# Two-layer network of attention, gated recurrence, MLP and latent attention with pooling

A Trainium2 kernel in Tile, and a series of changes to it. Each change is traced through the code, then its result is given.

The kernel keeps activations feature-major in 128 x 1024 pages taken from tagged Tile pools, mainly `pg` with 30 slots, `tp` with 8 and `ld` with 2. Most products split each operand into a high and a low F32R part and sum three matmuls per tile in PSUM; ScalarE and VectorE evacuate PSUM and, with GpSimd, scale and split, and SP issues the DMAs. Python generators such as `positions`, `proj_q`, `pool_branch` and `mla_proj` are advanced with `run`, so that their instructions are traced between the matmuls of other phases. Tile orders every access to a tile by its recorded reads and writes, and a slot passes on when all accessors of its former tile are done. The second block computes pooled branches and latent attention, with masks in `mkd` and a `causal` flag derived from the position input.

## The inputs

The reference program's inputs, by name, type and shape:

~~~text
x: float32 [1, 1024, 1024]
rel_bias: float32 [32, 8]
hgrn_lb: float32 [1, 512]
ln_mix_g: float32 [1, 1024]
w_in: float32 [1, 1024, 7748]
q_norm_g: float32 [1, 64]
k_norm_g: float32 [1, 64]
hgrn_norm_g: float32 [1, 128]
conv_w: float32 [1, 3, 512]
w_up_attn: float32 [1, 512, 1024]
w_up_hgrn: float32 [1, 512, 1024]
w_up_conv: float32 [1, 512, 1024]
w_out: float32 [1, 1024, 1024]
ln_mlp_g: float32 [1, 1024]
w_mlp_up: float32 [1, 1024, 4096]
w_mlp_down: float32 [1, 4096, 1024]
positions_2: int32 [1, 1024]
w_in_2: float32 [1024, 2368]
q_norm_g_2: float32 [512]
w_uq_2: float32 [512, 768]
kv_norm_g_2: float32 [256]
w_ukv_2: float32 [256, 1024]
pool_w_2: float32 [4, 128, 128]
pool_scale_2: float32 [512]
w_out_2: float32 [1024, 1024]
ln_g_2: float32 [1, 1024]
ln_b_2: float32 [1, 1024]
~~~

## The kernel

This version passes the check below. Parts that the changes do not touch are left out, as marked.

~~~python
from contextlib import ExitStack
from itertools import chain, cycle, zip_longest
import numpy as np
import concourse.bass as bass
from concourse import mybir
from concourse._compat import with_exitstack
F32 = mybir.dt.float32
F32R = mybir.dt.float32r
BF16 = mybir.dt.bfloat16
I32 = mybir.dt.int32
U8 = mybir.dt.uint8
I8 = mybir.dt.int8
ACTF = mybir.ActivationFunctionType
ALU = mybir.AluOpType
AX = mybir.AxisListType
PSUM = bass.MemoryType.PSUM
DRAM = bass.MemoryType.DRAM
T = 1024
D = 1024
NB = 8
EPS = 1e-6
NEG = -1.0e30
NPAGE = 30
NTEMP = 8
TEMPS = frozenset("""junk rl vr iwT mx cc u y th jk eq cs xc lvi thg zt zm e l1 hi E eG kd kdT S sq oh vt p PT ws pl
    jd sg2 pi pf ang sinT cosT ph plo ti mt rt sw knr woH woL""".split())
TC = {"schedule_with_timeline_sim": True, "auto_bufs": True}
LOWEST = -1.0e38
VEC_ROWS = (
# ... lines 30 to 32 left out
VCOL = {}
# ... lines 34 to 37 left out
NVEC = _n
def shape_constants():
# ... lines 40 to 47 left out
    inv = np.tile(inv.astype(np.float32), 4)[:, None]
# ... lines 49 to 64 left out
def tile_net(ctx: ExitStack, tc, a, out):
    nc = tc.nc
    PE, ACT, DVE, POOL, SP = nc.tensor, nc.scalar, nc.vector, nc.gpsimd, nc.sync
    const = ctx.enter_context(tc.tile_pool(name="const", bufs=1))
    pgp = ctx.enter_context(tc.tile_pool(name="pg", bufs=NPAGE))
    tpp = ctx.enter_context(tc.tile_pool(name="tp", bufs=NTEMP))
    wrp = ctx.enter_context(tc.tile_pool(name="wr", bufs=2))
    wsp = ctx.enter_context(tc.tile_pool(name="ws", bufs=2))
    wfp = ctx.enter_context(tc.tile_pool(name="wf", bufs=5))
    smp = ctx.enter_context(tc.tile_pool(name="sm", bufs=10))
    fmp = ctx.enter_context(tc.tile_pool(name="fm", bufs=3, space=PSUM))
    spp = ctx.enter_context(tc.tile_pool(name="sp", bufs=4, space=PSUM))
    pyp = ctx.enter_context(tc.tile_pool(name="py", bufs=1, space=PSUM))
    ldp = ctx.enter_context(tc.tile_pool(name="ld", bufs=2))
    qlp = ctx.enter_context(tc.tile_pool(name="ql", bufs=3))
    stp = ctx.enter_context(tc.tile_pool(name="st", bufs=2))
    drp = ctx.enter_context(tc.tile_pool(name="dr", bufs=1, space=DRAM))
    uid = [0]
    def nm(s):
        uid[0] += 1
        return f"{s}_{uid[0]}"
    def page(dt=F32, s="pg"):
        shape = [128, 4096 if dt == I8 else 2048 if dt == BF16 else 1024]
        if s in TEMPS:
            return tpp.tile(shape, dt, tag="tp", name=nm(s))
        return pgp.tile(shape, dt, tag="pg", name=nm(s))
    def pg_page(dt=F32, s="pg"):
        return pgp.tile([128, 1024], dt, tag="pg", name=nm(s))
    def tp_page(dt=F32, s="tp"):
        return tpp.tile([128, 1024], dt, tag="tp", name=nm(s))
    def load(src, s="ld", rows=128, cols=1024):
        t = ldp.tile([128, 1024], F32, tag="ld", name=nm(s))
        SP.dma_start(out=t[0:rows, 0:cols], in_=src)
        return t
    def stage(s="st", dt=F32):
        return stp.tile([128, 1024], dt, tag="st", name=nm(s))
    def small(n, dt=F32):
        return smp.tile([128, n], dt, tag=f"sm{n}", name=nm("sml"))
    def sps():
        return spp.tile([128, 512], F32, tag="sp", name=nm("sp"))
    def dram(shape, s):
        return drp.tile(shape, F32, tag=s, name=s)
    def run(g, n=1):
        for _ in range(n):
            if next(g, 1) == 1:
                return
    def act(out, in_, func=ACTF.Copy, **kw):
        return ACT.activation(out=out, in_=in_, func=func, **kw)
    def f(ap):
        return ap.bitcast(F32)
    def load_raw(w, c0, n, kt, r0=0, home=None):
        raw = home(s="wr") if home else wrp.tile([128, 1024], F32, tag="wr", name=nm("wr"))
        v = raw[:, 0:kt * n].rearrange("p (k c) -> p k c", k=kt)
        SP.dma_start(out=v, in_=w[r0:r0 + kt * 128, c0:c0 + n].rearrange("(k p) c -> p k c", p=128))
        return v
    CP = const.tile([128, 1024], F32, name="CP")
    CF = CP[:, 0:280]
    SP.dma_start(out=CF[:, :a["c_f32"].shape[1]], in_=a["c_f32"])
    g0 = const.tile([8, 128], F32, name="g0")
# ... lines 124 to 143 left out
    VEC = CP[:, 856:856 + NVEC]
    def vcol(name, i=0):
        return VEC[:, VCOL[name] + i:VCOL[name] + i + 1]
    gps = sps()
    PE.transpose(out=gps[:, 0:8], in_=g0, identity=ident[0:8, 0:8])
    VEC0 = const.tile([128, 8], F32, name="VEC0")
    DVE.tensor_copy(out=VEC0, in_=gps[:, 0:8])
    def split(src, H, L, scale=None):
        if scale is None:
            act(H, src)
            DVE.tensor_tensor(out=L, in0=src, in1=f(H), op=ALU.subtract)
        else:
            act(H, src, scale=scale)
            DVE.scalar_tensor_tensor(out=L, in0=src, scalar=scale, in1=f(H), op0=ALU.mult, op1=ALU.subtract)
    def split_w(v):
        kt, n = v.shape[1], v.shape[2]
        t = wsp.tile([128, 2, 1024], F32R, tag="ws", name=nm("ws"))
        H, L = (t[:, i, 0:kt * n].rearrange("p (k c) -> p k c", k=kt) for i in range(2))
        act(H, v)
        POOL.tensor_tensor(out=L, in0=v, in1=f(H), op=ALU.subtract)
        return H, L
    def wtiles(w, c0, c1, kt, r0=0, first=None):
        rc = 1024 // kt
        for cr in range(c0, c1, rc):
            n = min(rc, c1 - cr)
            H, L = split_w(first if first is not None and cr == c0 else load_raw(w, cr, n, kt, r0))
            for cm in range(0, n, 128):
                w_ = min(128, n - cm)
                yield (H[:, :, cm:cm + w_], L[:, :, cm:cm + w_])
    def fm(WW, XX):
        H, L = WW
        M = H.shape[2]
        kt = len(XX)
        for n in range(2):
            cs = slice(n * 512, (n + 1) * 512)
            ps = fmp.tile([128, 512], F32, tag="fm", name=nm("fm"))
            for k in range(kt):
                XH, XL = XX[k]
                for i, (w_, x_) in enumerate(((H, XH), (H, XL), (L, XH))):
                    PE.matmul(ps[0:M], w_[:, k, :], x_[:, cs], start=(k == 0 and i == 0), stop=(k == kt - 1 and i == 2))
            yield ps, cs
    def split_w2(v):
        kt = v.shape[1]
        W = wsp.tile([128, 2, 1024], F32R, tag="ws", name=nm("ws"))[:, 0, 0:kt * 128].rearrange("p (k c) -> p k c", k=kt)
        split(v, W[:, :, 0:64], W[:, :, 64:128])
        return W
    def fm2(W, XX):
        kt = len(XX)
        for n in range(2):
            cs = slice(n * 512, (n + 1) * 512)
            ps = fmp.tile([128, 512], F32, tag="fm", name=nm("fm"))
            for k in range(kt):
                PE.matmul(ps, W[:, k, :], XX[k][0][:, cs], start=k == 0, stop=k == kt - 1)
                if k < kt - 1:
                    PE.matmul(ps[0:64], W[:, k, 0:64], XX[k][1][:, cs], start=False, stop=False)
                if k == kt - 2:
                    PE.matmul(ps[0:64], W[:, k + 1, 0:64], XX[k + 1][1][:, cs], start=False, stop=False)
            yield ps, cs
    def rsqrt_small(dst, src, n, scale, eps=EPS):
        t = small(n)
        DVE.tensor_scalar(out=t[:, 0:n], in0=src, scalar1=scale, scalar2=eps, op0=ALU.mult, op1=ALU.add)
        POOL.tensor_tensor(out=dst, in0=t[:, 0:n], in1=nhalf[:, 0:n], op=ALU.pow)
    def ssq_tok(sq, ps, col, rhs, start=True, stop=True, g=1):
        for i in range(NB):
            PE.matmul(ps[:, col(i):col(i) + g], sq[:, i * 128:(i + 1) * 128], rhs[:, 0:g], start=start, stop=stop)
    def transposes(n0, n1, src):
        ps = sps()
        for i in range(n0, n1):
            t = src(i)
            PE.transpose(out=ps[:, (i - n0) * 128:(i - n0 + 1) * 128], in_=t, identity=ident[0:t.shape[0], 0:t.shape[0]])
        return ps[:, 0:(n1 - n0) * 128]
    def bcast_tok(src_col, reps, use):
        def rows(i):
            s = src_col(i)
            G = s.shape[1]
            b = smp.tile([128, 128], F32, tag="bc", name=nm("bc"), bufs=3)
# ... lines 220 to 224 left out
    HALF = (slice(0, 512), slice(512, 1024))
    last = [None]
    def half(s, home=None):
        return (home or page)(s=s)[:, 0:512]
    def x_forms(ev, od, home, put, late=False):
        e0, e1, o0, o1 = ev[:, HALF[0]], ev[:, HALF[1]], od[:, HALF[0]], od[:, HALF[1]]
        def diff(x_, y_):
            t = half("xt", home) if late else qlp.tile([128, 1024], F32, tag="ql", name=nm("xt"))[:, 0:512]
            DVE.tensor_tensor(out=t, in0=x_, in1=y_, op=ALU.subtract)
            return t
        def form(p, src):
            t = home(F32R, "xf").rearrange("p (a c) -> p a c", a=2)
            split(src, t[:, 0], t[:, 1])
            put(p, (t[:, 0], t[:, 1]))
# ... lines 239 to 253 left out
    def w_forms(raw, kt):
        (a11, a12), (a21, a22) = ((r[:, 0:kt:2], r[:, 1:kt:2]) for r in raw)
        def diff(x_, y_, op=ALU.subtract):
            t = qlp.tile([128, 1024], F32, tag="ql", name=nm("sf"))[:, 0:512][:, 0:kt * 64].rearrange("p (k c) -> p k c", c=128)
            DVE.tensor_tensor(out=t, in0=x_, in1=y_, op=op)
            return t
        def parts(src):
            t = wfp.tile([128, 2, 512], F32R, tag="wf", name=nm("wf"))
            H, L = (t[:, i, 0:kt * 64].rearrange("p (k c) -> p k c", c=128) for i in range(2))
            act(H, src)
            POOL.tensor_tensor(out=L, in0=src, in1=f(H), op=ALU.subtract)
            return H, L
# ... lines 266 to 274 left out
    def products(wf, XF, use, between=None, to=None, fill=iter(())):
        J = len(XF[0])
        held = []
        def prod(p):
            H, L = next(wf)
            ps = fmp.tile([128, 512], F32, tag="fm", name=nm("fm"))
            for j in range(J):
                XH, XL = XF[p][j]
# ... lines 283 to 289 left out
        def plus(dst, ps, add):
            DVE.tensor_tensor(out=dst, in0=add, in1=ps, op=ALU.add)
            return dst
# ... lines 293 to 312 left out
    ss0 = const.tile([128, 8], F32, name="ss0")
    rs0 = const.tile([128, 8], F32, name="rs0")
# ... lines 315 to 325 left out
    SA = [page(F32R, "qis") for _ in range(4)]
    wgen = wtiles(w_in, 768, 1024, 8, first=w0)
    for j in range(2):
        for ps, cs in fm(next(wgen), hT):
            for e in range(2):
                S = SA[2 * j + e]
# ... lines 332 to 342 left out
    iw = const.tile([128, 8, 4], F32, name="iw")
# ... lines 344 to 347 left out
    vr = ldp.tile([128, 1024], F32, tag="ld", name="vr")
# ... lines 349 to 362 left out
    def score(b):
        W = (b + 1) * 128
# ... lines 365 to 383 left out
    def gate(b, gen, tile_):
        for ps, cs in fm(next(gen), hT):
            act(tile_[:, cs], ps, ACTF.Tanh, scale=0.5)
    def gate_w(b):
        return wtiles(w_in, 4676 + b * D, 4676 + (b + 1) * D, 8)
# ... lines 389 to 395 left out
    def split_pages(pages):
        r = []
        for p_ in pages:
            H, L = page(F32R, "spH"), page(F32R, "spL")
# ... lines 400 to 403 left out
    def search():
        groups = {"D": [2, 3, 4, 5], "A": [6, 7]}
        thr, cnt, msk = {}, {}, {}
        for gname, bl in groups.items():
            n = len(bl)
            thr[gname] = const.tile([128, n], I32, name=f"thr{gname}")
            msk[gname] = const.tile([128, n], I32, name=f"msk{gname}")
            cnt[gname] = const.tile([128, n], F32, name=f"cnt{gname}")
        jda = page(I8, "jd")
        jd, ja = jda[:, 0:1024], jda[:, 1024:2048]
        def count(gname, i, b, ref, op=ALU.is_ge, dst=None):
            W = (b + 1) * 128
# ... lines 416 to 428 left out
        for bit in range(30, -1, -1):
            B = 1 << bit
            B2 = (1 << (bit - 1)) if bit else 0
            yield
            for gname, bl in groups.items():
# ... lines 434 to 436 left out
                for i, b in enumerate(bl):
                    W = (b + 1) * 128
# ... lines 439 to 469 left out
        for gname, bl in groups.items():
            for i, b in enumerate(bl):
                W = (b + 1) * 128
# ... lines 473 to 530 left out
    def gates():
        for b in (0, 1):
            gg = gate_w(b)
            for m in range(NB):
                th = stage("th")
                gate(b, gg, th)
                SP.dma_start(out=gated[b][m], in_=th)
                yield
    def norm_heads(W, vc, qg):
# ... lines 540 to 545 left out
        for i in range(NB):
            PE.matmul(ss[:, 2 * i:2 * i + 2], sq[:, i * 128:(i + 1) * 128], blk2, start=True, stop=True)
        rk = small(16)
        rsqrt_small(rk, ss[:, 0:16], 16, 1.0 / 64)
# ... lines 550 to 552 left out
    gq8 = const.tile([128, 1], F32, name="gq8")
# ... lines 554 to 558 left out
    ps = sps()
    PE.matmul(ps[0:8, 0:384], rb_sb[0:32, :], oh[0:32, 0:384], start=True, stop=True)
    far = small(1)
    DVE.tensor_copy(out=far[0:8], in_=ps[0:8, 127:128])
    tr = stage("tr")
    DVE.tensor_scalar(out=tr[0:8, 0:384], in0=ps[0:8, 0:384], scalar1=far[0:8], scalar2=None, op0=ALU.subtract)
    nbt = dram([8, 128 * 384], "nbt")
    for h in range(8):
        SP.dma_start(out=nbt[h:h + 1].rearrange("o (p j) -> o p j", j=384),
                     in_=tr[h:h + 1, 0:384].unsqueeze(1).to_broadcast([1, 128, 384]))
        nbd.append(nbt[h, 127:127 + 383 * 128].rearrange("(p j) -> p j", j=383)[:, 0:256])
    VS, KK, QQ = [], {}, {}
    def proj_kv():
        ga = wtiles(w_in, 512, 768, 8)
        kn = page(s="kn")
        tail = norm_heads(next(ga), vcol("k_norm_g"), kn)
        run(tail)
        yield
        vt = page(s="vt")
        for ps, cs in fm(next(ga), hT):
            act(vt[:, cs], ps)
        run(tail)
        yield
        run(tail, 9)
        for g in range(2):
            o = 64 * g
            khh, kll = KK[g] = page(F32R, "khh"), page(F32R, "kll")
            act(khh[o:o + 64], kn[o:o + 64])
            act(khh[64 - o:128 - o], kn[o:o + 64])
            DVE.tensor_tensor(out=kll[o:o + 64], in0=kn[o:o + 64], in1=f(khh[o:o + 64]), op=ALU.subtract)
            DVE.tensor_tensor(out=kll[64 - o:128 - o], in0=kn[o:o + 64], in1=f(khh[o:o + 64]), op=ALU.subtract)
        VS.extend(page(F32R, "vhl").rearrange("p (b c) -> p b c", b=8) for g in range(2))
        for n in range(2):
            ps = transposes(4 * n, 4 * n + 4, lambda i: vt[:, i * 128:(i + 1) * 128])
            pv3 = ps.rearrange("p (b g c) -> p b g c", b=4, g=2)
            bs = slice(4 * n, 4 * n + 4)
            for g in range(2):
                act(VS[g][:, bs, 0:64], pv3[:, :, g, :])
                DVE.tensor_tensor(out=VS[g][:, bs, 64:128], in0=pv3[:, :, g, :], in1=f(VS[g][:, bs, 0:64]),
                                  op=ALU.subtract)
    gaq = wtiles(w_in, 0, 512, 8)
    def proj_q(j):
        qn = page(s="qn")
        yield from norm_heads(next(gaq), gq8, qn)
        yield
        QQ[j] = []
        for e in range(2):
            o = 64 * e
            S = page(F32R, "qs")
            act(S[o:o + 64], qn[o:o + 64])
            DVE.tensor_tensor(out=S[64 - o:128 - o], in0=qn[o:o + 64], in1=f(S[o:o + 64]), op=ALU.subtract)
            QQ[j].append(S)
    yad = dram([4, 128, 1024], "yad")
    def unit_a(j, b):
        if b == NB - 1:
            for e in range(2):
                SP.dma_start(out=nb_t[:, e, :], in_=nbd[2 * j + e])
        QS, nb = QQ[j], nb_t
        khh, kll = KK[j // 2]
        W = (b + 1) * 128
        nw = min(W, 256)
        fw = W - nw
        PP = []
        sme = small(2)
        am = amask[b]
        nmk2 = qlp.tile([128, 1024], F32, tag="ql", name=nm("nmk"))[:, 0:512].rearrange("p (e c) -> p e c", e=2)
        POOL.tensor_tensor(out=nmk2[:, :, 0:nw], in0=am[:, fw:W].unsqueeze(1).to_broadcast([128, 2, nw]),
                           in1=nb[:, :, 256 - nw:256], op=ALU.add)
        for e in range(2):
            p_ = page(s="p")
            top = None
            c = min(fw, 512) or W
            for c0, c1 in ((0, c), (c, W)):
                if c0 == c1:
                    continue
                ps = sps()
                for kx, st in ((khh, True), (kll, False)):
                    PE.matmul(ps[:, 0:c1 - c0], QS[e][:, b * 128:(b + 1) * 128], kx[:, c0:c1], start=st, stop=not st)
                for i0, i1, mk in ((c0, min(c1, fw), am), (max(c0, fw), c1, nmk2[:, e])):
                    if i0 >= i1:
                        continue
                    o = 0 if mk is am else fw
                    mn = small(1)
                    DVE.tensor_tensor_reduce(out=p_[:, i0:i1], in0=ps[:, i0 - c0:i1 - c0], in1=mk[:, i0 - o:i1 - o],
                                             scale=-1.0, scalar=3.0e38 if top is None else top, op0=ALU.add,
                                             op1=ALU.min, accum_out=mn)
                    top = mn
            act(p_[:, 0:W], p_[:, 0:W], ACTF.Exp, scale=-1.0, bias=top, accum_out=sme[:, e:e + 1])
            PP.append(p_)
        ri = small(2)
        DVE.reciprocal(out=ri, in_=sme)
        for e in range(2):
            POOL.tensor_scalar(out=PP[e][:, 0:W], in0=PP[e][:, 0:W], scalar1=ri[:, e:e + 1], scalar2=1.0,
                              op0=ALU.mult, op1=ALU.mult)
        return PP
    def unit_b(j, b, PP):
        g = j // 2
        y = smp.tile([128, 128], F32, tag="yb", name=nm("y"), bufs=2)
        py = pyp.tile([128, 256], F32, tag="py", name=nm("py"))
        for s0 in range(0, b + 1, 2):
# ... lines 659 to 665 left out
            PT = stage("PT", F32R).rearrange("p (a b) -> p a b", a=2)
# ... lines 667 to 672 left out
        lo = smp.tile([128, 256], F32, tag="nmk", name=nm("lo"), bufs=2)
# ... lines 674 to 678 left out
    LV = const.tile([128, 7 * 64 + 128], U8, name="LV")
# ... lines 680 to 682 left out
    lb = const.tile([128, 6, 4], F32, name="lb")
# ... lines 684 to 695 left out
    ghalf = const.tile([128, 1], F32, name="ghalf")
# ... lines 697 to 702 left out
    def c8(t):
        return t.rearrange("p (c i) -> p c i", c=8)
# ... lines 705 to 707 left out
    def head_pre(hd):
# ... lines 709 to 724 left out
        G = page(s="G")
# ... lines 726 to 744 left out
    def head_core(hd):
        sg, G, kk, q, iT = hd_in.pop(hd)
        aT = aT2[hd % 2]
        def halves(t, m):
            v = t.rearrange("p (s i) -> p s i", i=2 * m)
            return v[:, :, 0:m], v[:, :, m:2 * m]
        for li, m in enumerate((64, 32, 16, 8, 4, 2)):
            Ga, Gb = halves(G, m)
            E = page(s="E")
# ... lines 754 to 758 left out
            ql = qlp.tile([128, 1024], F32, tag="ql", name=nm("ql"))[:, 0:512]
# ... lines 760 to 762 left out
            if m >= 32:
                EK = qlp.tile([128, 1024], F32, tag="ql", name=nm("ek"))[:, 0:512]
# ... lines 765 to 785 left out
        E = page(s="E")
# ... lines 787 to 819 left out
        S = page(s="S")
# ... lines 821 to 845 left out
        for i in range(NB):
            PE.matmul(ss[:, i:i + 1], sq[:, i * 128:(i + 1) * 128], ones2[:, 0:1], start=True, stop=True)
        rh = small(8)
        rsqrt_small(rh, ss[:, 0:8], 8, 1.0 / 128)
        yield
        DVE.tensor_tensor(out=o_, in0=o_, in1=sg, op=ALU.mult)
        S = (page(F32R, "yH"), page(F32R, "yL")) if hd == 3 else None
        def scaled(rb, cs):
            DVE.tensor_tensor(out=o_[:, cs], in0=o_[:, cs], in1=rb, op=ALU.mult)
            if S:
                split(o_[:, cs], S[0][:, cs], S[1][:, cs])
        bcast_tok(lambda i: rh[:, i:i + 1], 128, scaled)
        if S:
            yhS.append(S)
        else:
            SP.dma_start(out=yhd[hd], in_=o_)
    gts = gates()
    q0 = proj_q(0)
    for _ in proj_kv():
        pass
    for _ in q0:
        run(gts)
    units = [(j, b) for j in range(4) for b in range(NB - 1, -1, -1)]
    PP = [unit_a(*u) for u in units[:2]]
    nxt = iter(())
    for n, (j, b) in enumerate(units):
        if n % 8 == 0:
            nxt = proj_q(j + 1) if j < 3 else head_pre(0)
        run(nxt, 9 if n % 8 == 6 else 1)
        if n + 2 < len(units):
            PP.append(unit_a(*units[n + 2]))
        unit_b(j, b, PP.pop(0))
        if n % 2 and n % 8 != 1:
            run(gts)
    run(nxt, 9)
    run(gts, 99)
    del VS, KK, QQ
    cores = [head_core(hd) for hd in range(4)]
    for hd in range(3):
        nxt = head_pre(hd + 1)
        for n, _ in enumerate(cores[hd]):
            if n < 4:
                run(nxt)
        run(nxt, 9)
    del hT
# ... lines 891 to 923 left out
    for m in range(NB):
        H, L = page(F32R, "mH"), page(F32R, "mL")
# ... lines 926 to 930 left out
    mkd = drp.tile([4, 128, 2048], BF16, tag="mkd", name="mkd")
    def positions():
# ... lines 933 to 939 left out
        MAGIC = 12582912.0
# ... lines 941 to 958 left out
        pr = smp.tile([128, 128], I32, tag="bc", name="pr", bufs=3)
        SP.dma_start(out=pr[0:8, :], in_=pos.rearrange("o (b p) -> (o b) p", b=8))
        p12 = smp.tile([128, 2, 128], I32, tag="nmk", name="p12", bufs=2)
        DVE.tensor_scalar(out=p12[0:8, 0, :], in0=pr[0:8, :], scalar1=-4096, scalar2=None, op0=ALU.bitwise_and)
        DVE.tensor_scalar(out=p12[0:8, 1, :], in0=pr[0:8, :], scalar1=4095, scalar2=None, op0=ALU.bitwise_and)
        p12f = smp.tile([128, 2, 128], F32, tag="nmk", name="p12f", bufs=2)
        DVE.tensor_copy(out=p12f[0:8], in_=p12[0:8])
        pq = const.tile([128, 2, 8], F32, name="pq")
        ps = sps()
        for i in range(2):
            PE.transpose(out=ps[:, 8 * i:8 * i + 8], in_=p12f[0:8, i, :], identity=ident[0:8, 0:8])
        DVE.tensor_copy(out=pq.rearrange("p a b -> p (a b)"), in_=ps[:, 0:16])
        ph, pl_ = page(s="ph"), page(s="plo")
        ti = page(I32, "ti")
# ... lines 973 to 977 left out
        for b in range(NB):
            yield
            if b % 2 == 0:
                mk = stp.tile([128, 2048], BF16, tag="st", name=nm("mk"))
            t = page(s="mt")
            DVE.tensor_scalar(out=t, in0=ph, scalar1=pq[:, 0, b:b + 1], scalar2=None, op0=ALU.subtract)
            DVE.scalar_tensor_tensor(out=t, in0=pl_, scalar=pq[:, 1, b:b + 1], in1=t, op0=ALU.subtract, op1=ALU.add)
            DVE.tensor_scalar(out=mk[:, (b % 2) * 1024:(b % 2 + 1) * 1024], in0=t, scalar1=0.0, scalar2=NEG,
                              op0=ALU.is_gt, op1=ALU.mult)
            if b < NB - 1:
                DVE.tensor_reduce(out=fl[:, b:b + 1], in_=mk[:, (b % 2) * 1024 + (b + 1) * 128:(b % 2 + 1) * 1024],
                                  op=ALU.max, axis=AX.X)
            if b % 2:
                SP.dma_start(out=mkd[b // 2], in_=mk)
        flm = small(1)
        DVE.tensor_reduce(out=flm, in_=fl, op=ALU.max, axis=AX.X)
        ps = sps()
        PE.transpose(out=ps[0:1, 0:128], in_=flm, identity=ident)
        DVE.tensor_reduce(out=flm[0:1], in_=ps[0:1, 0:128], op=ALU.max, axis=AX.X)
        DVE.tensor_scalar(out=causal, in0=flm[0:1], scalar1=-1.0, scalar2=None, op0=ALU.is_lt)
    fl = const.tile([128, 7], F32, name="fl")
    causal = const.tile([1, 1], I32, name="causal")
    ps_ = positions()
    x1d = dram([8, 128, 1024], "x1d")
    XF = [[] for _ in range(7)]
    gw = wtiles(a["w_out"][0], 0, D, 8)
    sa = None
    forms = []
    for m in range(NB):
        xm = x1[m]
        for ps, cs in fm(next(gw), mS):
            DVE.tensor_tensor(out=xm[:, cs], in0=xm[:, cs], in1=ps, op=ALU.add)
        SP.dma_start(out=x1d[m], in_=xm)
        sq = stage("sq")
        act(sq, xm, ACTF.Square)
        if m == 0:
            sa = sq
        else:
            DVE.tensor_tensor(out=sa, in0=sa, in1=sq, op=ALU.add)
# ... lines 1017 to 1024 left out
    def tok_rstd(sa, n):
        ss = sps()
        for i in range(NB):
            PE.matmul(ss[:, i:i + 1], sa[:, i * 128:(i + 1) * 128], ones2[:, 0:1], start=True, stop=True)
        r = const.tile([128, 8], F32, name=nm("rstd"))
        rsqrt_small(r, ss[:, 0:8], 8, 1.0 / n)
        return r
    def spread(r, t):
        bcast_tok(lambda i: r[:, i:i + 1], 128, lambda rb, cs: act(t[:, cs], rb))
        return t
    r2B = ldp.tile([128, 1024], F32, tag="ld", name="r2B")
# ... lines 1036 to 1047 left out
        def use(e, n, c):
            cs = HALF[n]
            DVE.scalar_tensor_tensor(out=t[e][:, cs], in0=c, scalar=0.0, in1=r2B[:, cs], op0=ALU.max, op1=ALU.mult)
# ... lines 1051 to 1058 left out
    def u_load(g):
        r = []
        for i in range(4):
            r.append(page(F32R, "uL"))
            SP.dma_start(out=f(r[i]), in_=ud[4 * g + i])
        return r
    def u_pages(g, raw=None):
        r = []
        for L in raw or u_load(g):
            H = page(F32R, "uH")
# ... lines 1069 to 1072 left out
    NG = 8
# ... lines 1074 to 1082 left out
    XF = [[] for _ in range(7)]
# ... lines 1084 to 1086 left out
    def x2_out(m):
        t = stage("x2o")
        for n in range(2):
            act(t[:, HALF[n]], transposes(4 * n, 4 * n + 4, lambda i: x1[m][:, i * 128:(i + 1) * 128]), scale=alpha)
        SP.dma_start(out=x2d[:, :, m * 128:(m + 1) * 128].rearrange("b p c -> p b c"),
                     in_=t.rearrange("p (b c) -> p b c", b=8))
    for g in range(NG):
        nxt = u_pages(g + 1) if g < NG - 1 else []
        gd = wtiles(a["w_mlp_down"][0], 0, D, 4, r0=512 * g)
        for m in range(NB):
            for ps, cs in fm(next(gd), cur):
                DVE.tensor_tensor(out=x1[m][:, cs], in0=x1[m][:, cs], in1=ps, op=ALU.add)
            if g < NG - 1:
                run(ps_)
            elif m % 2:
                forms.append(x_forms(x1[m - 1], x1[m], tp_page if m == 1 else pg_page, lambda p, t_: XF[p].append(t_),
                                     m > 3))
                if m < 4:
                    run(forms.pop(), 9)
                    x2_out(m - 1)
                    x2_out(m)
        cur = nxt
        if g == NG - 2:
            run(ps_, 99)
    del cur, nxt
    forms = zip_longest(*forms)
    run(forms, 2)
    w2 = a["w_in_2"]
    homes = cycle((None, pg_page))
    def pair_forms(c0, c1):
        home = next(homes)
        return w_forms([load_raw(w2, c, 128, 8, home=home) for c in (c0, c1)], 8)
    def ql_page(s="ql", dt=F32):
        return qlp.tile([128, 1024], dt, tag="ql", name=nm(s))
    def ld_page(s="ld"):
        return ldp.tile([128, 1024], F32, tag="ld", name=nm(s))
    krd = dram([64, 1024], "krd")
    def rotary_key():
        W = split_w2(load_raw(w2, 768, 64, 8, home=ld_page))
        t = stage("krt")
        for n, of in enumerate(((0, 1), (4, 0, 2))):
            ps = fmp.tile([128, 512], F32, tag="fm", name=nm("fm"))
            tiles = [(2 * j + (p in (1, 2)), XF[p][j]) for j in range(4) for p in of]
            for i, (k, X) in enumerate(tiles):
                PE.matmul(ps, W[:, k, :], X[0], start=i == 0, stop=i == len(tiles) - 1)
                if i < len(tiles) - 1:
                    PE.matmul(ps[0:64], W[:, k, 0:64], X[1], start=False, stop=False)
                if i == len(tiles) - 2:
                    k, X = tiles[-1]
                    PE.matmul(ps[0:64], W[:, k, 0:64], X[1], start=False, stop=False)
            act(t[0:64, HALF[n]], ps[64:128])
            DVE.tensor_tensor(out=t[0:64, HALF[n]], in0=t[0:64, HALF[n]], in1=ps[0:64], op=ALU.add)
        sw = stage("krs")
        for o in (0, 32):
            SP.dma_start(out=sw[o:o + 32], in_=t[32 - o:64 - o])
        for t_, i in ((t, 1), (sw, 0)):
            cs = ld_page("cs")
            SP.dma_start(out=cs[0:64], in_=rotd[i, 0:64])
            DVE.tensor_tensor(out=t_[0:64], in0=t_[0:64], in1=cs[0:64], op=ALU.mult)
        DVE.tensor_tensor(out=t[0:64], in0=t[0:64], in1=sw[0:64], op=ALU.add)
        SP.dma_start(out=krd, in_=t[0:64])
    rs_ = {}
    qsc = const.tile([128, 8], F32, name="qsc")
    psc = const.tile([128, 4], F32, name="psc")
# ... lines 1151 to 1157 left out
    LG = {"q": "q_norm_g_2", "kv": "kv_norm_g_2"}
    def silu2(dst, c):
        th = half("th", tp_page)
        act(th, c, ACTF.Tanh, scale=0.5)
        DVE.scalar_tensor_tensor(out=dst, in0=th, scalar=1.0, in1=c, op0=ALU.add, op1=ALU.mult)
    def gate_pair(j, fill):
        t = [stage("ga") for _ in range(2)]
        products(pair_forms(832 + 256 * j, 960 + 256 * j), XF, lambda e, n, c: silu2(t[e][:, HALF[n]], c), fill=fill)
        for e in range(2):
            SP.dma_start(out=gad[2 * j + e], in_=t[e])
    def pool_pair(g, fill=iter(())):
        t = [stage("ug") for _ in range(2)]
        def use(e, n, c):
            if e:
                silu2(t[1][:, HALF[n]], c)
            else:
                act(t[0][:, HALF[n]], c)
        products(pair_forms(1344 + 128 * g, 1856 + 128 * g), XF, use, fill=fill)
        SP.dma_start(out=ud_[g], in_=t[0])
        SP.dma_start(out=sgd[g], in_=t[1])
    def pool_branch(g):
        w = (2, 4, 8, 16)[g]
        u, s_, t = (pg_page(s="po") for _ in range(3))
        SP.dma_start(out=u, in_=ud_[g])
        sg = ld_page("sg")
        SP.dma_start(out=sg, in_=sgd[g])
        src, n = u, 1
        while n < w:
            act(t[:, 0:n], src[:, 0:n])
            DVE.tensor_tensor(out=t[:, n:T], in0=src[:, n:T], in1=src[:, 0:T - n], op=ALU.add)
            src, s_, t = t, t, s_
            n *= 2
            yield
        pl = t
        DVE.scalar_tensor_tensor(out=pl, in0=s_, scalar=1.0 / w, in1=u, op0=ALU.mult, op1=ALU.subtract)
        t = small(16)
        DVE.tensor_tensor(out=t[:, 0:w - 1], in0=s_[:, 0:w - 1], in1=rcnt[:, 0:w - 1], op=ALU.mult)
        DVE.tensor_tensor(out=pl[:, 0:w - 1], in0=t[:, 0:w - 1], in1=u[:, 0:w - 1], op=ALU.subtract)
        yield
        H, L = page(F32R, "plH"), page(F32R, "plL")
        split(pl, H, L)
        raw = smp.tile([128, 128], F32, tag="yb", name=nm("wp"), bufs=2)
        SP.dma_start(out=raw, in_=a["pool_w_2"][g])
        W = smp.tile([128, 2, 128], F32R, tag="nmk", name=nm("wp"), bufs=2)
        split(raw, W[:, 0], W[:, 1])
        yield
        yield
        yb = pl
        for ps, cs in fm((W[:, 0:1, :], W[:, 1:2, :]), [(H, L)]):
            DVE.scalar_tensor_tensor(out=yb[:, cs], in0=ps, scalar=psc[:, g:g + 1], in1=sg[:, cs], op0=ALU.mult,
                                     op1=ALU.mult)
        SP.dma_start(out=ybd[g], in_=yb)
    def lat_pair(p_, sa, fill=iter(()), keep=False):
        fresh = [p_ != 1, p_ != 1]
        if keep:
            S = [(page(F32R, "latH"), page(F32R, "latL")) for _ in range(2)]
            lat["q"] += S
            to = None
        else:
            t = [stage("lat") for _ in range(2)]
            def to(e, n):
                return t[e][:, HALF[n]]
        def use(e, n, c):
            cs = HALF[n]
            if fresh[n]:
                act(sa[:, cs], c, ACTF.Square)
                fresh[n] = False
            else:
                sq = half("sq", tp_page)
                act(sq, c, ACTF.Square)
                POOL.tensor_tensor(out=sa[:, cs], in0=sa[:, cs], in1=sq, op=ALU.add)
            if keep:
                H, L = S[e]
                split(c, H[:, cs], L[:, cs], scale=vcol("q_norm_g_2", 2 * p_ + e))
        products(pair_forms(256 * p_, 256 * p_ + 128), XF, use, to=to, fill=fill)
        if not keep:
            for e in range(2):
                SP.dma_start(out=latd[2 * (p_ // 2) + e], in_=t[e])
    def lat_load(name, n, o, after):
        S = []
        for j in range(n):
            L = page(F32R, "latL")
            with tc.issue_after(after):
                SP.dma_start(out=f(L), in_=latd[o + j])
            H = page(F32R, "latH")
            split(f(L), H, L, scale=vcol(LG[name], j))
            S.append((H, L))
        lat[name] = S + lat[name]
# ... lines 1246 to 1248 left out
    del x1
    rotary_key()
    pool_pair(3)
    pool_pair(2)
    pool_pair(1)
    fill = chain(*(pool_branch(g) for g in (3, 2, 1, 0)))
    pool_pair(0, fill)
    gate_pair(1, fill)
    sa = ld_page("sa")
    lat_pair(2, sa, fill)
    rs_["kv"] = tok_rstd(sa, 256)
    sa = ld_page("sa")
    lat_pair(0, sa, fill)
    after = last[0]
    lat_pair(1, sa, fill, keep=True)
    run(fill, 9)
    del XF
    krH, krL = page(F32R, "krH"), page(F32R, "krL")
    for o in (0, 64):
        SP.dma_start(out=f(krL[o:o + 64]), in_=krd)
    split(f(krL), krH, krL)
    lat_load("kv", 2, 2, after)
    lat_load("q", 2, 0, after)
    rs_["q"] = tok_rstd(sa, 512)
    DVE.tensor_scalar(out=qsc, in0=rs_["q"], scalar1=-(192.0 ** -0.5), scalar2=None, op0=ALU.mult)
    rkvB = spread(rs_["kv"], page(s="rkvB"))
    def rope(W, X, rows):
        t = page(s="rt")
        for ps, cs in fm(W, X):
            act(t[:, cs], ps)
        sw = page(s="sw")
        for o in range(0, rows, 64):
            SP.dma_start(out=sw[o:o + 32], in_=t[o + 32:o + 64])
            SP.dma_start(out=sw[o + 32:o + 64], in_=t[o:o + 32])
        DVE.tensor_tensor(out=t[0:rows], in0=t[0:rows], in1=cosB[0:rows], op=ALU.mult)
        DVE.tensor_tensor(out=sw[0:rows], in0=sw[0:rows], in1=sinB[0:rows], op=ALU.mult)
        DVE.tensor_tensor(out=t[0:rows], in0=t[0:rows], in1=sw[0:rows], op=ALU.add)
        return t
    sinB, cosB = page(s="sinB"), page(s="cosB")
    SP.dma_start(out=sinB, in_=rotd[0])
    SP.dma_start(out=cosB, in_=rotd[1])
    wuq, wukv = a["w_uq_2"], a["w_ukv_2"]
    HD = {}
    def mla_proj(h):
        def home(s):
            if h:
                return page(F32R, s)
            return wfp.tile([128, 1024], F32R, tag="wf", name=nm(s)) if s != "VL" else ql_page(s, F32R)
        gkv = wtiles(wukv, h * 256, h * 256 + 256, 2)
        t = page(s="knr")
        KH, KL = home("KH"), home("KL")
        for ps, cs in fm(next(gkv), lat["kv"]):
            DVE.tensor_tensor(out=t[:, cs], in0=rkvB[:, cs], in1=ps, op=ALU.mult)
            split(t[:, cs], KH[:, cs], KL[:, cs])
        yield
        t = page(s="vt")
        for ps, cs in fm(next(gkv), lat["kv"]):
            DVE.tensor_tensor(out=t[:, cs], in0=rkvB[:, cs], in1=ps, op=ALU.mult)
        VH, VL = home("VH"), home("VL")
        for n in range(2):
            cs = slice(512 * n, 512 * n + 512)
            split(transposes(4 * n, 4 * n + 4, lambda i: t[:, i * 128:(i + 1) * 128]), VH[:, cs], VL[:, cs])
        yield
        QH, QL = home("QH"), home("QL")
        for ps, cs in fm(next(wtiles(wuq, h * 192, h * 192 + 128, 4)), lat["q"]):
            split(ps, QH[:, cs], QL[:, cs])
        HD[h] = (QH, QL, KH, KL, VH, VL)
    first = mla_proj(0)
    run(first, 2)
    QR = []
    for pr_ in range(2):
        raw = wrp.tile([128, 1024], F32, tag="wr", name=nm("wr"))
        rv = raw[:, 0:512].rearrange("p (k e c) -> p k e c", k=4, e=2)
        for e in range(2):
            c = (2 * pr_ + e) * 192 + 128
            SP.dma_start(out=rv[:, :, e, :], in_=wuq[:, c:c + 64].rearrange("(k p) c -> p k c", p=128))
        qr = rope(split_w(raw[:, 0:512].rearrange("p (k c) -> p k c", k=4)), lat["q"], 128)
        for e in range(2):
            o = 64 * e
            S = page(F32R, "qr")
            act(S[o:o + 64], qr[o:o + 64])
            DVE.tensor_tensor(out=S[64 - o:128 - o], in0=qr[o:o + 64], in1=f(S[o:o + 64]), op=ALU.subtract)
            QR.append(S)
    del cosB, sinB
    run(first)
    HD0 = HD.pop(0)
    def rest(causal_):
        ya2 = []
        def widths(c, b):
            W = (b + 1) * 128 if c else T
            return [(o, min(o + 512, W)) for o in range(0, W, 512)]
        def mla_a(c, h, t4):
            QH, QL, KH, KL, VH, VL = HD[h]
            PP = []
            sme = small(2)
            mk = ldp.tile([128, 2048], BF16, tag="ld", name=nm("mk"))
            SP.dma_start(out=mk, in_=mkd[t4])
            for i in range(2):
                b = 2 * t4 + i
                qs = slice(b * 128, (b + 1) * 128)
                p_ = page(s="p")
                mn = small(2)
                ws = widths(c, b)
                for j, (o, e) in enumerate(ws):
                    ps = sps()
                    cs = slice(o, e)
                    for n, (l_, r_) in enumerate(((QH, KH), (QH, KL), (QL, KH), (QR[h], krH), (QR[h], krL))):
                        PE.matmul(ps[:, 0:e - o], l_[:, qs], r_[:, cs], start=(n == 0), stop=(n == 4))
                    DVE.tensor_tensor_reduce(out=p_[:, cs], in0=ps[:, 0:e - o], in1=mk[:, i * 1024 + o:i * 1024 + e],
                                             scale=qsc[:, b:b + 1], scalar=mn[:, j - 1:j] if j else 3.0e38,
                                             op0=ALU.add, op1=ALU.min, accum_out=mn[:, j:j + 1])
                w = slice(0, ws[-1][1])
                act(p_[:, w], p_[:, w], ACTF.Exp, scale=-1.0, bias=mn[:, len(ws) - 1:len(ws)], accum_out=sme[:, i:i + 1])
                PP.append(p_)
            ri = small(2)
            DVE.reciprocal(out=ri, in_=sme)
            for i in range(2):
                w = slice(0, widths(c, 2 * t4 + i)[-1][1])
                act(PP[i][:, w], PP[i][:, w], scale=ri[:, i:i + 1])
            return PP
        def mla_b(c, h, t4, PP):
            QH, QL, KH, KL, VH, VL = HD[h]
# ... lines 1371 to 1373 left out
            py = pyp.tile([128, 256], F32, tag="py", name=nm("py"))
            nk = 2 * t4 + 2 if c else NB
            for s0 in range(0, nk, 2):
# ... lines 1377 to 1385 left out
                PT = page(F32R, "PT").rearrange("p (a b) -> p a b", a=2)
# ... lines 1387 to 1389 left out
                else:
                    split(pt, PT[:, 0], PT[:, 1])
                for s in range(2):
                    k = s0 + s
                    ks = slice(k * 128, (k + 1) * 128)
                    r = 128 if tri_ and s else 0
                    for n, (l_, i) in enumerate(((VH, 0), (VH, 1), (VL, 0))):
                        PE.matmul(py[:, r:256], l_[:, ks], PT[:, i, s * 256 + r:(s + 1) * 256], start=(k == 0 and n == 0),
                                  stop=(k == nk - 1 and n == 2))
            cs = slice(t4 * 256, (t4 + 1) * 256)
            sga = smp.tile([128, 256], F32, tag="nmk", name=nm("sga"), bufs=2)
            SP.dma_start(out=sga, in_=gad[h][:, cs])
            DVE.tensor_tensor(out=yh_[:, cs], in0=sga, in1=py, op=ALU.mult)
        units = [(h, t) for h in range(4) for t in range(4)]
        def attend(c):
            HD[0] = HD0
            PP = mla_a(c, 0, 0)
            for n, (h, t) in enumerate(units):
                if t == 0:
                    nxt = mla_proj(h + 1) if h < 3 else iter(())
                if t == 3:
                    run(nxt, 9)
                PN = mla_a(c, *units[n + 1]) if n + 1 < len(units) else None
                mla_b(c, h, t, PP)
                PP = PN
                if t == 3:
                    HD.pop(h)
                else:
                    run(nxt)
        attend(causal_)
        cS = lat["kv"] + [QR[0:2], QR[2:4]] + lat["q"]
        for g in range(4):
            split(load(ybd[g], "yb"), *cS[g])
        for h in range(4):
            split(ya2[h], *cS[4 + h], scale=0.5)
        cS = cS[4:] + cS[:4]
        del ya2
        lgB, lbB = page(s="lgB"), page(s="lbB")
        SP.dma_start(out=lgB, in_=a["ln_g_2"].to_broadcast([128, 1024]))
        SP.dma_start(out=lbB, in_=a["ln_b_2"].to_broadcast([128, 1024]))
        z = []
        for i in range(NB):
# ... lines 1432 to 1435 left out
        st6 = smp.tile([128, 8, 4, 6], F32, tag="st6", name=nm("st6"), bufs=1)
        HV = ((DVE, slice(0, 768)), (POOL, slice(768, 1024)))
        def wo_split(c):
            WH, WL = [], []
            for k2 in range(2):
                v = load_raw(wo2, c, 256, 4, r0=512 * k2)
                H, L = page(F32R, "woH"), page(F32R, "woL")
# ... lines 1443 to 1448 left out
        for p_, chunks in enumerate(((0,), (256,), (512, 768))):
            W2 = [wo_split(c) for c in chunks]
            for i in range(NB):
                ts = slice(i * 128, (i + 1) * 128)
                apart = p_ == 2 and i == NB - 1
                for ci, (WH, WL) in enumerate(W2):
# ... lines 1455 to 1460 left out
                    for k in range(NB):
                        XH, XL = cS[k]
# ... lines 1463 to 1493 left out
_INS = ['x', 'rel_bias', 'hgrn_lb', 'ln_mix_g', 'w_in', 'q_norm_g', 'k_norm_g', 'hgrn_norm_g', 'conv_w', 'w_up_attn',
        'w_up_hgrn', 'w_up_conv', 'w_out', 'ln_mlp_g', 'w_mlp_up', 'w_mlp_down', 'positions_2', 'w_in_2',
        'q_norm_g_2', 'w_uq_2', 'kv_norm_g_2', 'w_ukv_2', 'pool_w_2', 'pool_scale_2', 'w_out_2', 'ln_g_2', 'ln_b_2']
def kernel(**inputs):
# ... lines 1498 to 1503 left out
    aps = {name: nc.dram_tensor(name, v.shape, mybir.dt.from_np(v.dtype), kind="ExternalInput").ap()
           for name, v in arrays.items()}
    out = nc.dram_tensor("out", (1, T, D), F32, kind="ExternalOutput").ap()
# ... lines 1507 to 1511 left out
~~~

## The check

Each version is built for the chip and then run in the instruction-level simulator with its race detector on. The run must end, and the outputs must be finite and agree with the reference within bounds. A version can fail by a data race (a PSUM bank conflict among them), a semaphore race, a deadlock, NaN or inf, wrong values, a read of memory that it has not written, or a refusal by the build. The simulator fills memory that was never written with NaN and refuses most reads of bytes that still belong to an earlier tile. Tile gives a tile its slot at its first write; tiles of one tag take their slots in the order in which the code first writes them, while other ready work may be reordered; a deadlock over slots is found when the kernel is built.

## Change 1, to the kernel above

This one passes the check and is taken as given; a later change starts from it.

~~~diff
--- before.py
+++ after.py
@@ -1188,25 +1188,22 @@
             src, s_, t = t, t, s_
             n *= 2
             yield
-        pl = t
-        DVE.scalar_tensor_tensor(out=pl, in0=s_, scalar=1.0 / w, in1=u, op0=ALU.mult, op1=ALU.subtract)
         t = small(16)
         DVE.tensor_tensor(out=t[:, 0:w - 1], in0=s_[:, 0:w - 1], in1=rcnt[:, 0:w - 1], op=ALU.mult)
-        DVE.tensor_tensor(out=pl[:, 0:w - 1], in0=t[:, 0:w - 1], in1=u[:, 0:w - 1], op=ALU.subtract)
-        yield
-        H, L = page(F32R, "plH"), page(F32R, "plL")
-        split(pl, H, L)
-        raw = smp.tile([128, 128], F32, tag="yb", name=nm("wp"), bufs=2)
-        SP.dma_start(out=raw, in_=a["pool_w_2"][g])
-        W = smp.tile([128, 2, 128], F32R, tag="nmk", name=nm("wp"), bufs=2)
-        split(raw, W[:, 0], W[:, 1])
-        yield
-        yield
-        yb = pl
-        for ps, cs in fm((W[:, 0:1, :], W[:, 1:2, :]), [(H, L)]):
-            DVE.scalar_tensor_tensor(out=yb[:, cs], in0=ps, scalar=psc[:, g:g + 1], in1=sg[:, cs], op0=ALU.mult,
+        DVE.scalar_tensor_tensor(out=s_, in0=s_, scalar=1.0 / w, in1=u, op0=ALU.mult, op1=ALU.subtract)
+        DVE.tensor_tensor(out=s_[:, 0:w - 1], in0=t[:, 0:w - 1], in1=u[:, 0:w - 1], op=ALU.subtract)
+        W = smp.tile([128, 128], F32, tag="yb", name=nm("wp"), bufs=2)
+        SP.dma_start(out=W, in_=a["pool_w_2"][g])
+        sg = ld_page("sg")
+        SP.dma_start(out=sg, in_=sgd[g])
+        yield
+        yield
+        for cs in HALF:
+            ps = fmp.tile([128, 512], F32, tag="fm", name=nm("fm"))
+            PE.matmul(ps, W, s_[:, cs], start=True, stop=True)
+            DVE.scalar_tensor_tensor(out=s_[:, cs], in0=ps, scalar=psc[:, g:g + 1], in1=sg[:, cs], op0=ALU.mult,
                                      op1=ALU.mult)
-        SP.dma_start(out=ybd[g], in_=yb)
+        SP.dma_start(out=ybd[g], in_=s_)
     def lat_pair(p_, sa, fill=iter(()), keep=False):
         fresh = [p_ != 1, p_ != 1]
         if keep:
~~~

## Change 2, on top of change 1

This one passes the check and is taken as given; later changes start from it.

~~~diff
--- before.py
+++ after.py
@@ -180,7 +180,9 @@
             for k in range(kt):
                 XH, XL = XX[k]
                 for i, (w_, x_) in enumerate(((H, XH), (H, XL), (L, XH))):
-                    PE.matmul(ps[0:M], w_[:, k, :], x_[:, cs], start=(k == 0 and i == 0), stop=(k == kt - 1 and i == 2))
+                    ins = PE.matmul(ps[0:M], w_[:, k, :], x_[:, cs], start=(k == 0 and i == 0),
+                                    stop=(k == kt - 1 and i == 2))
+            last[0] = ins.ins
             yield ps, cs
     def split_w2(v):
         kt = v.shape[1]
@@ -563,9 +565,10 @@
     tr = stage("tr")
     DVE.tensor_scalar(out=tr[0:8, 0:384], in0=ps[0:8, 0:384], scalar1=far[0:8], scalar2=None, op0=ALU.subtract)
     nbt = dram([8, 128 * 384], "nbt")
+    nbr = dram([8, 384], "nbr")
+    SP.dma_start(out=nbr, in_=tr[0:8, 0:384])
+    SP.dma_start(out=nbt.rearrange("h (p j) -> h p j", j=384), in_=nbr.unsqueeze(1).to_broadcast([8, 128, 384]))
     for h in range(8):
-        SP.dma_start(out=nbt[h:h + 1].rearrange("o (p j) -> o p j", j=384),
-                     in_=tr[h:h + 1, 0:384].unsqueeze(1).to_broadcast([1, 128, 384]))
         nbd.append(nbt[h, 127:127 + 383 * 128].rearrange("(p j) -> p j", j=383)[:, 0:256])
     VS, KK, QQ = [], {}, {}
     def proj_kv():
@@ -861,11 +864,12 @@
             SP.dma_start(out=yhd[hd], in_=o_)
     gts = gates()
     q0 = proj_q(0)
-    for _ in proj_kv():
-        pass
+    for n, _ in enumerate(proj_kv()):
+        if n == 0:
+            run(gts)
     for _ in q0:
         run(gts)
-    units = [(j, b) for j in range(4) for b in range(NB - 1, -1, -1)]
+    units = [(j, b) for j in range(4) for b in (7, 0, 6, 1, 5, 2, 4, 3)]
     PP = [unit_a(*u) for u in units[:2]]
     nxt = iter(())
     for n, (j, b) in enumerate(units):
@@ -965,8 +969,9 @@
         DVE.tensor_copy(out=p12f[0:8], in_=p12[0:8])
         pq = const.tile([128, 2, 8], F32, name="pq")
         ps = sps()
-        for i in range(2):
-            PE.transpose(out=ps[:, 8 * i:8 * i + 8], in_=p12f[0:8, i, :], identity=ident[0:8, 0:8])
+        with tc.issue_after(last[0]):
+            for i in range(2):
+                PE.transpose(out=ps[:, 8 * i:8 * i + 8], in_=p12f[0:8, i, :], identity=ident[0:8, 0:8])
         DVE.tensor_copy(out=pq.rearrange("p a b -> p (a b)"), in_=ps[:, 0:16])
         ph, pl_ = page(s="ph"), page(s="plo")
         ti = page(I32, "ti")
@@ -989,10 +994,12 @@
                                   op=ALU.max, axis=AX.X)
             if b % 2:
                 SP.dma_start(out=mkd[b // 2], in_=mk)
+    def order_flag():
         flm = small(1)
         DVE.tensor_reduce(out=flm, in_=fl, op=ALU.max, axis=AX.X)
         ps = sps()
-        PE.transpose(out=ps[0:1, 0:128], in_=flm, identity=ident)
+        with tc.issue_after(last[0]):
+            PE.transpose(out=ps[0:1, 0:128], in_=flm, identity=ident)
         DVE.tensor_reduce(out=flm[0:1], in_=ps[0:1, 0:128], op=ALU.max, axis=AX.X)
         DVE.tensor_scalar(out=causal, in0=flm[0:1], scalar1=-1.0, scalar2=None, op0=ALU.is_lt)
     fl = const.tile([128, 7], F32, name="fl")
@@ -1106,8 +1113,6 @@
                     x2_out(m - 1)
                     x2_out(m)
         cur = nxt
-        if g == NG - 2:
-            run(ps_, 99)
     del cur, nxt
     forms = zip_longest(*forms)
     run(forms, 2)
@@ -1179,8 +1184,6 @@
         w = (2, 4, 8, 16)[g]
         u, s_, t = (pg_page(s="po") for _ in range(3))
         SP.dma_start(out=u, in_=ud_[g])
-        sg = ld_page("sg")
-        SP.dma_start(out=sg, in_=sgd[g])
         src, n = u, 1
         while n < w:
             act(t[:, 0:n], src[:, 0:n])
@@ -1193,7 +1196,8 @@
         DVE.scalar_tensor_tensor(out=s_, in0=s_, scalar=1.0 / w, in1=u, op0=ALU.mult, op1=ALU.subtract)
         DVE.tensor_tensor(out=s_[:, 0:w - 1], in0=t[:, 0:w - 1], in1=u[:, 0:w - 1], op=ALU.subtract)
         W = smp.tile([128, 128], F32, tag="yb", name=nm("wp"), bufs=2)
-        SP.dma_start(out=W, in_=a["pool_w_2"][g])
+        with tc.issue_after(last[0]):
+            SP.dma_start(out=W, in_=a["pool_w_2"][g])
         sg = ld_page("sg")
         SP.dma_start(out=sg, in_=sgd[g])
         yield
@@ -1246,6 +1250,7 @@
     del x1
     rotary_key()
     pool_pair(3)
+    order_flag()
     pool_pair(2)
     pool_pair(1)
     fill = chain(*(pool_branch(g) for g in (3, 2, 1, 0)))
@@ -1253,21 +1258,21 @@
     gate_pair(1, fill)
     sa = ld_page("sa")
     lat_pair(2, sa, fill)
-    rs_["kv"] = tok_rstd(sa, 256)
+    def kv_scales(sa):
+        yield
+        yield
+        with tc.issue_after(last[0]):
+            rs_["kv"] = tok_rstd(sa, 256)
+        yield
+    fill = chain(kv_scales(sa), fill)
     sa = ld_page("sa")
     lat_pair(0, sa, fill)
     after = last[0]
     lat_pair(1, sa, fill, keep=True)
     run(fill, 9)
     del XF
-    krH, krL = page(F32R, "krH"), page(F32R, "krL")
-    for o in (0, 64):
-        SP.dma_start(out=f(krL[o:o + 64]), in_=krd)
-    split(f(krL), krH, krL)
     lat_load("kv", 2, 2, after)
     lat_load("q", 2, 0, after)
-    rs_["q"] = tok_rstd(sa, 512)
-    DVE.tensor_scalar(out=qsc, in0=rs_["q"], scalar1=-(192.0 ** -0.5), scalar2=None, op0=ALU.mult)
     rkvB = spread(rs_["kv"], page(s="rkvB"))
     def rope(W, X, rows):
         t = page(s="rt")
@@ -1291,7 +1296,7 @@
             if h:
                 return page(F32R, s)
             return wfp.tile([128, 1024], F32R, tag="wf", name=nm(s)) if s != "VL" else ql_page(s, F32R)
-        gkv = wtiles(wukv, h * 256, h * 256 + 256, 2)
+        gkv = iter(wkv1) if h == 1 else wtiles(wukv, h * 256, h * 256 + 256, 2)
         t = page(s="knr")
         KH, KL = home("KH"), home("KL")
         for ps, cs in fm(next(gkv), lat["kv"]):
@@ -1326,9 +1331,19 @@
             act(S[o:o + 64], qr[o:o + 64])
             DVE.tensor_tensor(out=S[64 - o:128 - o], in0=qr[o:o + 64], in1=f(S[o:o + 64]), op=ALU.subtract)
             QR.append(S)
+    krH, krL = page(F32R, "krH"), page(F32R, "krL")
+    for o in (0, 64):
+        SP.dma_start(out=f(krL[o:o + 64]), in_=krd)
+    split(f(krL), krH, krL)
     del cosB, sinB
+    with tc.issue_after(last[0]):
+        rs_["q"] = tok_rstd(sa, 512)
+    DVE.tensor_scalar(out=qsc, in0=rs_["q"], scalar1=-(192.0 ** -0.5), scalar2=None, op0=ALU.mult)
     run(first)
     HD0 = HD.pop(0)
+    t = stage("wkv1", F32R).rearrange("p (a k c) -> p a k c", a=2, k=2)
+    split(load_raw(wukv, 256, 256, 2), t[:, 0], t[:, 1])
+    wkv1 = [(t[:, 0, :, c:c + 128], t[:, 1, :, c:c + 128]) for c in (0, 128)]
     def rest(causal_):
         ya2 = []
         def widths(c, b):
@@ -1404,6 +1419,8 @@
             for n, (h, t) in enumerate(units):
                 if t == 0:
                     nxt = mla_proj(h + 1) if h < 3 else iter(())
+                    if n == 0:
+                        run(nxt, 2)
                 if t == 3:
                     run(nxt, 9)
                 PN = mla_a(c, *units[n + 1]) if n + 1 < len(units) else None
~~~

## Change 3, on top of change 2

~~~diff
--- before.py
+++ after.py
@@ -565,10 +565,9 @@
     tr = stage("tr")
     DVE.tensor_scalar(out=tr[0:8, 0:384], in0=ps[0:8, 0:384], scalar1=far[0:8], scalar2=None, op0=ALU.subtract)
     nbt = dram([8, 128 * 384], "nbt")
-    nbr = dram([8, 384], "nbr")
-    SP.dma_start(out=nbr, in_=tr[0:8, 0:384])
-    SP.dma_start(out=nbt.rearrange("h (p j) -> h p j", j=384), in_=nbr.unsqueeze(1).to_broadcast([8, 128, 384]))
     for h in range(8):
+        SP.dma_start(out=nbt[h:h + 1].rearrange("o (p j) -> o p j", j=384),
+                     in_=tr[h:h + 1, 0:384].unsqueeze(1).to_broadcast([1, 128, 384]))
         nbd.append(nbt[h, 127:127 + 383 * 128].rearrange("(p j) -> p j", j=383)[:, 0:256])
     VS, KK, QQ = [], {}, {}
     def proj_kv():
@@ -864,12 +863,11 @@
             SP.dma_start(out=yhd[hd], in_=o_)
     gts = gates()
     q0 = proj_q(0)
-    for n, _ in enumerate(proj_kv()):
-        if n == 0:
-            run(gts)
+    for _ in proj_kv():
+        pass
     for _ in q0:
         run(gts)
-    units = [(j, b) for j in range(4) for b in (7, 0, 6, 1, 5, 2, 4, 3)]
+    units = [(j, b) for j in range(4) for b in range(NB - 1, -1, -1)]
     PP = [unit_a(*u) for u in units[:2]]
     nxt = iter(())
     for n, (j, b) in enumerate(units):
@@ -994,7 +992,7 @@
                                   op=ALU.max, axis=AX.X)
             if b % 2:
                 SP.dma_start(out=mkd[b // 2], in_=mk)
-    def order_flag():
+        yield
         flm = small(1)
         DVE.tensor_reduce(out=flm, in_=fl, op=ALU.max, axis=AX.X)
         ps = sps()
@@ -1196,8 +1194,7 @@
         DVE.scalar_tensor_tensor(out=s_, in0=s_, scalar=1.0 / w, in1=u, op0=ALU.mult, op1=ALU.subtract)
         DVE.tensor_tensor(out=s_[:, 0:w - 1], in0=t[:, 0:w - 1], in1=u[:, 0:w - 1], op=ALU.subtract)
         W = smp.tile([128, 128], F32, tag="yb", name=nm("wp"), bufs=2)
-        with tc.issue_after(last[0]):
-            SP.dma_start(out=W, in_=a["pool_w_2"][g])
+        SP.dma_start(out=W, in_=a["pool_w_2"][g])
         sg = ld_page("sg")
         SP.dma_start(out=sg, in_=sgd[g])
         yield
@@ -1250,7 +1247,7 @@
     del x1
     rotary_key()
     pool_pair(3)
-    order_flag()
+    run(ps_, 99)
     pool_pair(2)
     pool_pair(1)
     fill = chain(*(pool_branch(g) for g in (3, 2, 1, 0)))
@@ -1271,6 +1268,10 @@
     lat_pair(1, sa, fill, keep=True)
     run(fill, 9)
     del XF
+    krH, krL = page(F32R, "krH"), page(F32R, "krL")
+    for o in (0, 64):
+        SP.dma_start(out=f(krL[o:o + 64]), in_=krd)
+    split(f(krL), krH, krL)
     lat_load("kv", 2, 2, after)
     lat_load("q", 2, 0, after)
     rkvB = spread(rs_["kv"], page(s="rkvB"))
@@ -1296,7 +1297,7 @@
             if h:
                 return page(F32R, s)
             return wfp.tile([128, 1024], F32R, tag="wf", name=nm(s)) if s != "VL" else ql_page(s, F32R)
-        gkv = iter(wkv1) if h == 1 else wtiles(wukv, h * 256, h * 256 + 256, 2)
+        gkv = wtiles(wukv, h * 256, h * 256 + 256, 2)
         t = page(s="knr")
         KH, KL = home("KH"), home("KL")
         for ps, cs in fm(next(gkv), lat["kv"]):
@@ -1331,19 +1332,12 @@
             act(S[o:o + 64], qr[o:o + 64])
             DVE.tensor_tensor(out=S[64 - o:128 - o], in0=qr[o:o + 64], in1=f(S[o:o + 64]), op=ALU.subtract)
             QR.append(S)
-    krH, krL = page(F32R, "krH"), page(F32R, "krL")
-    for o in (0, 64):
-        SP.dma_start(out=f(krL[o:o + 64]), in_=krd)
-    split(f(krL), krH, krL)
     del cosB, sinB
     with tc.issue_after(last[0]):
         rs_["q"] = tok_rstd(sa, 512)
     DVE.tensor_scalar(out=qsc, in0=rs_["q"], scalar1=-(192.0 ** -0.5), scalar2=None, op0=ALU.mult)
     run(first)
     HD0 = HD.pop(0)
-    t = stage("wkv1", F32R).rearrange("p (a k c) -> p a k c", a=2, k=2)
-    split(load_raw(wukv, 256, 256, 2), t[:, 0], t[:, 1])
-    wkv1 = [(t[:, 0, :, c:c + 128], t[:, 1, :, c:c + 128]) for c in (0, 128)]
     def rest(causal_):
         ya2 = []
         def widths(c, b):
~~~

The change restores the per-head `nbt` broadcasts, descending unit order and earlier `krH`/`krL` load, moves the flag code into `positions`, and removes `wkv1` and one `tc.issue_after`. Two things are to be checked: whether `krH` and `krL` obtain `pg` slots ahead of the `lat_load` pages without a cycle, and whether the resumed `positions` writes `causal` from a complete `fl` before its use.

After `del XF` the `pg` tiles are first written in the order `krL`, `krH`, then the pairs of `lat_load`. The four pages that `keep=True` put into `lat["q"]` stay live. Adding 2 for `krH` and `krL`, 8 for the loads, 1 for `rkvB`, 2 for `sinB` and `cosB` and 4 for `QR` gives 21, under `NPAGE` = 30. The pages of `XF` and of the pool branches have their readers traced above, in the products of `lat_pair` and up to `run(fill, 9)`. Those readers use neither `krH` nor `krL`, so a slot wait points only backwards and no circle forms. `krd` was filled in `rotary_key`, and Tile orders the load behind that store.

`fl` is [128, 7], and `if b < NB - 1` writes columns 0 to 6 inside `positions`. The flag lines stand after the loop and the added `yield` in the same generator. Whatever the 57 calls of `run(ps_)` leave undone, `run(ps_, 99)` after `pool_pair(3)` drives to its end. The `tensor_reduce` over `fl` follows its seven writers, and `causal` is written before `rest` is traced.

Verdict: it passes the check.

Result: the version passed the check.

## Change 4, on top of change 2

~~~diff
--- before.py
+++ after.py
@@ -1196,8 +1196,7 @@
         DVE.scalar_tensor_tensor(out=s_, in0=s_, scalar=1.0 / w, in1=u, op0=ALU.mult, op1=ALU.subtract)
         DVE.tensor_tensor(out=s_[:, 0:w - 1], in0=t[:, 0:w - 1], in1=u[:, 0:w - 1], op=ALU.subtract)
         W = smp.tile([128, 128], F32, tag="yb", name=nm("wp"), bufs=2)
-        with tc.issue_after(last[0]):
-            SP.dma_start(out=W, in_=a["pool_w_2"][g])
+        SP.dma_start(out=W, in_=a["pool_w_2"][g])
         sg = ld_page("sg")
         SP.dma_start(out=sg, in_=sgd[g])
         yield
@@ -1250,7 +1249,7 @@
     del x1
     rotary_key()
     pool_pair(3)
-    order_flag()
+    run(ps_, 99)
     pool_pair(2)
     pool_pair(1)
     fill = chain(*(pool_branch(g) for g in (3, 2, 1, 0)))
~~~

The change removes `tc.issue_after` from the `W` load in `pool_branch` and replaces the call `order_flag()` with `run(ps_, 99)`. Two things are to be checked: whether the `W` load takes its `yb` slot only once the slot's earlier tile is finished with, and whether `causal` is written by code that is still called before it is read.

The `yb` tag has two slots, and each branch takes one `W` tile. A third `W` needs the slot of the first, whose accessors are its DMA and the two matmuls `PE.matmul(ps, W, s_[:, cs], start=True, stop=True)`. Those are traced in an earlier branch of the chain, and Tile waits for all accessors of the former tile. Removing `tc.issue_after` drops at most a compile-time ordering edge, so the load still lands in a free slot.

In the version it starts from, `positions` ends with the loop that fills `fl` and stores `mkd`. The reduction of `fl`, the transpose and `DVE.tensor_scalar(out=causal, in0=flm[0:1], ...)` are the body of `def order_flag():`. The diff keeps that definition and replaces its call with `run(ps_, 99)`.

`run(ps_, 99)` advances only `positions`, so it can finish `fl` and `mkd` but never enters `order_flag`. `causal = const.tile([1, 1], I32, name="causal")` merely names memory. When the flag that selects the attention width of `rest(causal_)` is read, its four bytes have had no writer; a chip would take leftover bytes for the flag.

Verdict: it reads memory that it has not written, or goes out of bounds.

Result: the version read memory that it had not written, or went out of bounds.

~~~text
RuntimeError: Attempt to read data for sbuf tensor causal_9226 (id: 1180) accessed memory that's uninitialized
~~~

## Change 5, on top of change 2

~~~diff
--- before.py
+++ after.py
@@ -1258,13 +1258,7 @@
     gate_pair(1, fill)
     sa = ld_page("sa")
     lat_pair(2, sa, fill)
-    def kv_scales(sa):
-        yield
-        yield
-        with tc.issue_after(last[0]):
-            rs_["kv"] = tok_rstd(sa, 256)
-        yield
-    fill = chain(kv_scales(sa), fill)
+    rs_["kv"] = tok_rstd(sa, 256)
     sa = ld_page("sa")
     lat_pair(0, sa, fill)
     after = last[0]
~~~

The change removes the `kv_scales` generator and calls `tok_rstd(sa, 256)` directly after `lat_pair(2, sa, fill)`, without `tc.issue_after`. Two things are to be checked: whether the first `sa` can be read and give up its `ld` slot while `sg` and the second `sa` need slots, and whether `fill`, without the `kv_scales` steps, still completes every `pool_branch` by `run(fill, 9)`.

`lat_pair(2, sa, fill)` has `fresh` true for both halves, so each half of the first `sa` is set by `Square` and then added to. `tok_rstd(sa, 256)` now stands on the next line, and its eight matmuls are the last readers. They need that `sa`, `ones2` and one of four `sp` banks, and no other `ld` tile. The second `sa` is first written later, in `lat_pair(0, sa, fill)`. Each branch has one `sg`, read before the next branch begins. The two `ld` slots thus hold one `sa` and one `sg`, and the second `sa` can take the slot that these matmuls free.

A branch yields log2(w) + 2 times: 6, 5, 4 and 3 for `w` = 16, 8, 4, 2, together 18. `kv_scales` had put three more yields into the chain, making 21. The five calls that receive `fill` and the closing `run(fill, 9)` are unchanged, so the same steps now meet three yields fewer. Every `ybd[g]` store is traced before `load(ybd[g], "yb")`.

Verdict: it passes the check.

Result: the version passed the check.
